# Emission order of the phase script, and the softmax denominator and probability scaling in the attention front stage

A Trainium2 kernel in Tile, reviewed for correctness before it was run.

## The reference

~~~python
import math
import jax, jax.numpy as jnp
from jax import lax
import numpy as np
D_MODEL = 1024
BATCH = 1
SEQ = 1024
DEPTH = 1
D_MIX = D_MODEL
HEAD_DIM = 64
D_ATTN = D_MIX // 2
D_CONV = D_MIX - D_ATTN
N_HEADS = D_ATTN // HEAD_DIM
N_KV_HEADS = 2
GQA_GROUP = N_HEADS // N_KV_HEADS
D_KV = N_KV_HEADS * HEAD_DIM
WINDOW = 128
BLOCK = WINDOW
CONV_WIDTH = 31
N_BUCKETS = 32
MAX_DISTANCE = 128
D_FF = 2816
FFN_CONV_WIDTH = 3
LN_EPS = 1e-5
DEEPNORM_ALPHA = (2.0 * DEPTH) ** 0.25
DEEPNORM_BETA = (8.0 * DEPTH) ** -0.25
Q_END = D_ATTN
K_END = Q_END + D_KV
V_END = K_END + D_KV
A_END = V_END + D_CONV
D_IN = A_END + D_CONV
kernel_name = "hybrid_swa_sink_conformer_convffn_deepnorm"
def layer_norm(x, g, b):
    xf = x.astype(jnp.float32)
    mu = jnp.mean(xf, axis=-1, keepdims=True)
    var = jnp.mean(jnp.square(xf - mu), axis=-1, keepdims=True)
    y = (xf - mu) * lax.rsqrt(var + LN_EPS)
    return (y * g.astype(jnp.float32) + b.astype(jnp.float32)).astype(x.dtype)
def rms_norm(x, g):
    xf = x.astype(jnp.float32)
    y = xf * lax.rsqrt(jnp.mean(jnp.square(xf), axis=-1, keepdims=True) + LN_EPS)
    return (y * g.astype(jnp.float32)).astype(x.dtype)
def causal_depthwise_conv(x, w, b):
    k, c = w.shape
    y = lax.conv_general_dilated(
        x, w[:, None, :].astype(x.dtype), window_strides=(1,), padding=[(k - 1, 0)],
        dimension_numbers=("NWC", "WIO", "NWC"), feature_group_count=c)
    return y + b
def t5_causal_bucket(n):
    max_exact = N_BUCKETS // 2
    nf = jnp.maximum(n, max_exact).astype(jnp.float32)
    large = max_exact + (jnp.log(nf / max_exact) / math.log(MAX_DISTANCE / max_exact)
                         * (N_BUCKETS - max_exact)).astype(jnp.int32)
    large = jnp.minimum(large, N_BUCKETS - 1)
    return jnp.where(n < max_exact, n, large)
def sliding_window_gqa(q, k, v, sinks, rel_bias_table):
    b, s = q.shape[:2]
    nb = s // BLOCK
    qb = q.reshape(b, nb, BLOCK, N_KV_HEADS, GQA_GROUP, HEAD_DIM)
    def band(t):
        t = t.reshape(b, s, N_KV_HEADS, HEAD_DIM)
        tp = jnp.pad(t, ((0, 0), (BLOCK, 0), (0, 0), (0, 0)))
        tp = tp.reshape(b, nb + 1, BLOCK, N_KV_HEADS, HEAD_DIM)
        return jnp.concatenate([tp[:, :-1], tp[:, 1:]], axis=2)
    kb, vb = band(k), band(v)
    scale = HEAD_DIM ** -0.5
    scores = jnp.einsum("bnqhgd,bnkhd->bhgnqk", qb, kb).astype(jnp.float32) * scale
    qi = jnp.arange(BLOCK)[:, None]
    kj = jnp.arange(2 * BLOCK)[None, :]
    dist = qi + BLOCK - kj
    band_ok = (dist >= 0) & (dist < WINDOW)
    bias = rel_bias_table[t5_causal_bucket(jnp.maximum(dist, 0))]
    bias = bias.astype(jnp.float32).transpose(2, 0, 1).reshape(
        N_KV_HEADS, GQA_GROUP, BLOCK, 2 * BLOCK)
    key_pos = jnp.arange(nb)[:, None] * BLOCK - BLOCK + jnp.arange(2 * BLOCK)[None, :]
    mask = band_ok[None] & (key_pos >= 0)[:, None, :]
    scores = jnp.where(mask, scores + bias[:, :, None], -jnp.inf)
    sink = sinks.astype(jnp.float32).reshape(N_KV_HEADS, GQA_GROUP)[None, :, :, None, None, None]
    m = jnp.maximum(jnp.max(scores, axis=-1, keepdims=True), sink)
    p = jnp.exp(scores - m)
    denom = jnp.sum(p, axis=-1, keepdims=True) + jnp.exp(sink - m)
    probs = (p / denom).astype(v.dtype)
    out = jnp.einsum("bhgnqk,bnkhd->bnqhgd", probs, vb)
    return out.reshape(b, s, D_ATTN)
def conformer_conv_group(a, gate, dw_w, dw_b, ln_g, ln_b):
    h = a * jax.nn.sigmoid(gate)
    h = causal_depthwise_conv(h, dw_w, dw_b)
    h = layer_norm(h, ln_g, ln_b)
    return jax.nn.silu(h)
def hybrid_mixer(x, w_in, b_in, sinks, rel_bias_table, conv_dw_w, conv_dw_b,
                 conv_ln_g, conv_ln_b, attn_out_gain, conv_out_gain, w_out, b_out):
    proj = x @ w_in + b_in
    q, k, v, a, gate = jnp.split(proj, [Q_END, K_END, V_END, A_END], axis=-1)
    y_attn = sliding_window_gqa(q, k, v, sinks, rel_bias_table)
    y_conv = conformer_conv_group(a, gate, conv_dw_w, conv_dw_b, conv_ln_g, conv_ln_b)
    y = jnp.concatenate([rms_norm(y_attn, attn_out_gain),
                         rms_norm(y_conv, conv_out_gain)], axis=-1)
    return y @ w_out + b_out
def conv_ffn(x, w_up, dw_w, dw_b, w_down):
    h = causal_depthwise_conv(x @ w_up, dw_w, dw_b)
    g, u = jnp.split(h, 2, axis=-1)
    return (jax.nn.silu(g) * u) @ w_down
def setup_inputs(seed: int = 0) -> dict:
    key = jax.random.key(seed)
    ks = jax.random.split(key, 24)
    f32 = jnp.float32
    L = DEPTH
    def nrm(k, shape, scale):
        return jax.random.normal(k, shape, f32) * scale
    return {
        "x": nrm(ks[0], (BATCH, SEQ, D_MODEL), 1.0),
        "w_in": nrm(ks[1], (L, D_MODEL, D_IN), D_MODEL ** -0.5),
        "b_in": nrm(ks[2], (L, D_IN), 0.02),
        "attn_sinks": nrm(ks[3], (L, N_HEADS), 1.0),
        "rel_bias_table": nrm(ks[4], (N_BUCKETS, N_HEADS), 0.5),
        "conv_dw_w": nrm(ks[5], (L, CONV_WIDTH, D_CONV), CONV_WIDTH ** -0.5),
        "conv_dw_b": nrm(ks[6], (L, D_CONV), 0.02),
        "conv_ln_g": 1.0 + nrm(ks[7], (L, D_CONV), 0.02),
        "conv_ln_b": nrm(ks[8], (L, D_CONV), 0.02),
        "attn_out_gain": 1.0 + nrm(ks[9], (L, D_ATTN), 0.02),
        "conv_out_gain": 1.0 + nrm(ks[10], (L, D_CONV), 0.02),
        "w_out": nrm(ks[11], (L, D_MIX, D_MODEL), D_MIX ** -0.5 * DEEPNORM_BETA),
        "b_out": nrm(ks[12], (L, D_MODEL), 0.02),
        "ln1_g": 1.0 + nrm(ks[13], (L, D_MODEL), 0.02),
        "ln1_b": nrm(ks[14], (L, D_MODEL), 0.02),
        "w_up": nrm(ks[15], (L, D_MODEL, 2 * D_FF), D_MODEL ** -0.5),
        "ffn_dw_w": nrm(ks[16], (L, FFN_CONV_WIDTH, 2 * D_FF), FFN_CONV_WIDTH ** -0.5),
        "ffn_dw_b": nrm(ks[17], (L, 2 * D_FF), 0.02),
        "w_down": nrm(ks[18], (L, D_FF, D_MODEL), D_FF ** -0.5 * DEEPNORM_BETA),
        "ln2_g": 1.0 + nrm(ks[19], (L, D_MODEL), 0.02),
        "ln2_b": nrm(ks[20], (L, D_MODEL), 0.02),
    }
def reference(x, w_in, b_in, attn_sinks, rel_bias_table, conv_dw_w, conv_dw_b,
              conv_ln_g, conv_ln_b, attn_out_gain, conv_out_gain, w_out, b_out,
              ln1_g, ln1_b, w_up, ffn_dw_w, ffn_dw_b, w_down, ln2_g, ln2_b):
    for l in range(DEPTH):
        mix = hybrid_mixer(x, w_in[l], b_in[l], attn_sinks[l], rel_bias_table,
                           conv_dw_w[l], conv_dw_b[l], conv_ln_g[l], conv_ln_b[l],
                           attn_out_gain[l], conv_out_gain[l], w_out[l], b_out[l])
        x = layer_norm(DEEPNORM_ALPHA * x + mix, ln1_g[l], ln1_b[l])
        ffn = conv_ffn(x, w_up[l], ffn_dw_w[l], ffn_dw_b[l], w_down[l])
        x = layer_norm(DEEPNORM_ALPHA * x + ffn, ln2_g[l], ln2_b[l])
    return x
_first_inputs = setup_inputs
def setup_inputs(seed=0):
    import zlib
    import numpy as np
    out = dict(_first_inputs(seed))
    spreads = {}
    factors = {'attn_sinks': 7.025,
     'conv_dw_b': 4.166,
     'conv_ln_g': 7.132,
     'conv_ln_b': 8.0,
     'attn_out_gain': 8.0,
     'conv_out_gain': 8.0,
     'b_out': 3.63,
     'ln1_b': 2.747,
     'ffn_dw_b': 7.027,
     'ln2_g': 2.835,
     'ln2_b': 2.95}
    for name, (base, spread) in spreads.items():
        noise = np.random.default_rng([zlib.crc32(name.encode()), seed]).standard_normal(out[name].shape)
        drawn = base * np.exp(spread * noise) if base else spread * noise
        out[name] = __import__('jax').numpy.asarray(drawn.astype(out[name].dtype))
    for name, factor in factors.items():
        out[name] = (out[name] * factor).astype(out[name].dtype)
    return out
_narrow_inputs = setup_inputs
def setup_inputs(seed=0):
    out = dict(_narrow_inputs(seed))
    wider = {'conv_ln_g': 4.41,
     'conv_ln_b': 4.1,
     'attn_out_gain': 4.74,
     'conv_out_gain': 4.2,
     'b_out': 4.16,
     'ln2_g': 3.17,
     'ln2_b': 3.19}
    for name, times in wider.items():
        mean = out[name].mean()
        out[name] = (mean + times * (out[name] - mean)).astype(out[name].dtype)
    return out
_drawn_inputs = setup_inputs
def setup_inputs(seed=0):
    import zlib
    import numpy as np
    out = dict(_drawn_inputs(seed))
    spreads = {}
    factors = {}
    for name, (base, spread) in spreads.items():
        noise = np.random.default_rng([zlib.crc32(name.encode()), seed]).standard_normal(out[name].shape)
        drawn = base * np.exp(spread * noise) if base else spread * noise
        out[name] = __import__('jax').numpy.asarray(drawn.astype(out[name].dtype))
    for name, factor in factors.items():
        out[name] = (out[name] * factor).astype(out[name].dtype)
    return out
~~~

## The kernel before

This version passed the check below.

Parts that the change does not touch are left out, as marked.

~~~python
from contextlib import ExitStack
import math
import numpy as np
import concourse.bass as bass
import concourse.tile as tile
from concourse import mybir
from concourse._compat import with_exitstack
F32 = mybir.dt.float32
F32R = mybir.dt.float32r
AF = mybir.ActivationFunctionType
ALU = mybir.AluOpType
P = 128
S = 1024
D = 1024
KT = D // P
NH = 8
HD = 64
DA = 512
W = 128
NB = S // W
HALF = 512
TB = HALF // P
KW = 31
DFF = 2816
NC = DFF // P
NBUCKET = 32
EPS = 1e-5
ALPHA = 2.0 ** 0.25
NEG = -1e30
LINE = 384
GROUP = 2
ALONE = 6
SCRIPT = ('0hx00j0hxixxiiiggacaaaaaaaaaaaaannnCCaaagagCkCqqaaaqqoAAAoA'
          'AAAAoAAoNAlAlNAlAlNAAAAfAfAAOOOfsOsssffLLLLffff')
SKEW = (1, 2, 5)
KOFF = (4, 5)
AHEAD = 1
LNM = (0, 0, 1, 1)
XM = (1, 1)
PT = {'x0': 'AT', 'x1': 'AS', 'glu0': 'AS', 'glu1': 'A', 'kv0': 'A', 'kv1': 'A', 'q0': 'A', 'q1': 'A', 'v0': 'T', 'v1': 'T',
      'joint': 'ATSACSYN',
      'tail': 'T', 'out0': 'A', 'out1': 'A', 'ln0': 'A', 'ln1': 'TCN', 'sum1': 'T', 'up0': 'A', 'up1': 'AY', 'down0': 'SY', 'down1': 'S'}
PS = {'A': 2, 'S': 2, 'T': 1, 'Y': 1, 'C': 1, 'N': 1}
UNIT = 512
BASE = 384
D0 = 74
LANES = {
    'raw': [D0, D0 + 2, D0 + 4], 'wh': [D0 + i for i in range(6, 12)], 'wl': [D0 + i for i in range(12, 17)],
    'z': [D0 + i for i in (17, 18, 19)], 'cy': [D0 + i for i in range(20, 28)], 'p': [D0 + i for i in range(28, 32)],
    'hank': [D0 + i for i in range(28, 32)], 'bias': [D0 + i for i in range(32, 36)], 'sq': [D0 + 36],
    'nsum': [8, 9], 'nz': [10], 'nsq': [48, 49, 50, 51], 'ph': [52, 54],
    'bo': [D0 + 20], 'g1': [D0 + 22], 'b1': [D0 + 20],
    'oh': [16, 17, 18, 19, 20, 21], 'ol': [22, 23, 24, 25, 26, 27], 'or': [28, 30],
    'gh': [40, 41, 42, 43], 'gl': [44, 45, 46, 47],
}
LANES_NORM1 = {'nsum': [44, 45], 'nz': [40], 'nsq': [42, 43, 46, 47]}
LANES_OUT1 = {'bo': [32], 'oh': [48, 49, 50, 51, 52], 'ol': [53, 54, 55, 38, 39], 'or': [34, 36]}
LANES_FFN = {'gh': [D0 + i for i in range(28, 32)], 'gl': [D0 + i for i in range(24, 28)]}
LANES_JOINT = {'z': [D0 + i for i in (17, 18, 19, 36)],
               'ts': [D0 + i for i in (32, 33, 34)], 'u': [D0 + i for i in (20, 21, 22, 23)]}
FREE = [i for a in (0, 1, 2, 3, 5) for i in range(8 * a, 8 * a + 8)]
LANES_END = {'g2': [D0 + 32], 'b2': [D0 + 34], 'wl': [D0 + i for i in range(12, 17)], 'gh': FREE[0:6], 'gl': FREE[6:12], 'dh': FREE[12:24], 'dl': FREE[24:36]}
@with_exitstack
def hybrid_layer_kernel(
    ctx: ExitStack,
    tc: tile.TileContext,
    x, w_in, b_in, attn_sinks, rel_bias_table, conv_dw_w, conv_dw_b,
    conv_ln_g, conv_ln_b, attn_out_gain, conv_out_gain, w_out, b_out,
    ln1_g, ln1_b, w_up, ffn_dw_w, ffn_dw_b, w_down, ln2_g, ln2_b,
    c_mats, c_line, out,
):
    nc = tc.nc
    ps = ctx.enter_context(tc.tile_pool(name="ps", bufs=4, space=bass.MemoryType.PSUM))
    dr = ctx.enter_context(tc.tile_pool(name="dr", bufs=1, space=bass.MemoryType.DRAM))
    lanes = {k: list(v) for k, v in LANES.items()}
    turn = {}
    placed = {}
    def at(byte, shape, dt=F32, tag="t"):
        key = (byte, tuple(shape), dt)
        if key not in placed:
            placed[key] = nc.alloc_sbuf_tensor_at(f"{tag}_{len(placed)}", list(shape), dt, offset=BASE + byte)[:]
        return placed[key]
    def sbt(shape, tag, dt=F32):
        lane = lanes[tag]
        k = turn.get(tag, 0) % len(lane)
        turn[tag] = k + 1
        return at(lane[k] * 4 * UNIT, shape, dt, tag)
    def psA(shape=(P, 512)):
        return ps.tile(list(shape), F32, name="psA", tag="A", bufs=PS["A"])
    def psB(shape=(P, 512), tag="T"):
        return ps.tile(list(shape), F32, name="ps" + tag, tag=tag, bufs=PS[tag])
    ps_turn = {}
    def psk(key, shape=(P, 512)):
        tags = PT[key]
        k = ps_turn[key] = ps_turn.get(key, -1) + 1
        return psB(shape, tags[k % len(tags)])
    def f(ap):
        return ap.bitcast(F32)
    order = mybir.DependencyInfo(mybir.DependencyClass.NoSync, mybir.DependencyReason.DATA)
    last_load = [None]
    last_bulk = [None]
    def chain(first, last):
        if last_bulk[0] is not None:
            tc.add_manual_dep(first.ins, last_bulk[0].ins.name, order, reason="matrix products keep their order")
        last_bulk[0] = last
    last_tap = [None]
    def tap(i):
        if last_tap[0] is not None:
            tc.add_manual_dep(i.ins, last_tap[0].ins.name, order, reason="one convolution tap at a time")
        last_tap[0] = i
    def load(dst, src):
        i = nc.sync.dma_start(out=dst, in_=src).ins
        if last_load[0] is not None:
            tc.add_manual_dep(i, last_load[0].name, order, reason="loads keep their order")
        last_load[0] = i
    tiny = at(111 * 4 * UNIT, [P, 408], F32, "tiny")
    rings, top = {}, [0]
    def ring(tag, w, n):
        if tag not in rings:
            rings[tag] = [top[0], 0, n]
            top[0] += w * n
        r = rings[tag]
        o = r[0] + r[1] % r[2] * w
        r[1] += 1
        return tiny[:, o:o + w]
    HC = 4 * (KW - 1 + HALF)
    def hconv_area(H):
        return at((56 + 8 * H) * 4 * UNIT, [P, 4, KW - 1 + HALF], F32, "hconv")
    def early(o, n, parts=P):
        return at(56 * 4 * UNIT + 4 * (HC + o), [P, n], F32, "early")[0:parts, :]
    const = at(72 * 4 * UNIT, [P, 8 * P], F32, "const")
    ident = const[:, 0:P]
    nc.scalar.dma_start(out=ident, in_=c_mats[0])
    ones = const[:, P:2 * P]
    nc.vector.memset(ones, 1.0 / 512.0)
    ones1 = const[:, 2 * P:3 * P]
    nc.vector.memset(ones1, 1.0)
    par = const[:, 3 * P:6 * P].rearrange("p (i c) -> p i c", c=P)
    carry = const[:, 6 * P:6 * P + 4 * NC].rearrange("p (u t) -> p u t", t=2)
    small = const[:, 6 * P + 4 * NC:]
    mhalf = small[:, 0:4]
    nc.vector.memset(mhalf, -0.5)
    bq8 = small[:, 4:8]
    sink = small[:, 8:16]
    nsink = small[:, 16:24]
    flip = early(0, P)
    nc.scalar.dma_start(out=flip, in_=c_mats[1])
    def r128(ap):
        return ap.rearrange("(r c) -> r c", c=P)
    pr1 = early(1 * P, P)
    pr2 = early(2 * P, P)
    pr3 = early(3 * P, P)
    nc.vector.memset(pr1, 0.0)
    nc.vector.memset(pr2, 0.0)
    nc.vector.memset(pr3, 0.0)
    def head_rows(dst, src):
        for g in range(2):
            nc.scalar.dma_start(
                out=dst[:, g * HD:(g + 1) * HD],
                in_=src[g * 256:(g + 1) * 256].rearrange("(i d) -> i d", d=HD))
    head_rows(pr1[0:4, :], b_in[0:512])
    nc.scalar.dma_start(out=pr1[4:14, :], in_=r128(b_in[512:1792]))
    nc.scalar.dma_start(out=pr1[14:18, :], in_=r128(conv_dw_b))
    nc.scalar.dma_start(out=pr2[0:124, :], in_=conv_dw_w.rearrange("k (r c) -> (k r) c", c=P))
    nc.scalar.dma_start(out=pr1[18:22, :], in_=r128(conv_ln_g))
    nc.scalar.dma_start(out=pr1[22:26, :], in_=r128(conv_ln_b))
    head_rows(pr1[26:30, :], attn_out_gain)
    nc.scalar.dma_start(out=pr1[30:34, :], in_=r128(conv_out_gain))
    nc.scalar.dma_start(out=pr1[34:78, :], in_=r128(ffn_dw_b))
    nc.scalar.dma_start(out=pr1[78:122, :], in_=r128(ffn_dw_w[2]))
    nc.scalar.dma_start(out=pr3[0:88, :], in_=ffn_dw_w[0:2].rearrange("k (r c) -> (k r) c", c=P))
    def parameters():
        tp = psB()
        for i, pr in enumerate((pr1, pr2, pr3)):
            nc.tensor.transpose(out=tp[:, i * P:(i + 1) * P], in_=pr, identity=ident)
        nc.vector.tensor_copy(out=par, in_=tp[:, 0:3 * P].rearrange("p (i c) -> p i c", c=P))
        nc.vector.tensor_scalar(out=bq8, in0=par[:, 0, 0:4], scalar1=-0.125, scalar2=None, op0=ALU.mult)
    def pcol(t, i):
        return par[:, t, i:i + 1]
    bk, bv = pcol(0, 4), pcol(0, 5)
    ba = [pcol(0, 6 + i) for i in range(4)]
    bg = [pcol(0, 10 + i) for i in range(4)]
    cdb = [pcol(0, 14 + i) for i in range(4)]
    clg = [pcol(0, 18 + i) for i in range(4)]
    clb = [pcol(0, 22 + i) for i in range(4)]
    gain = [pcol(0, 26 + i) for i in range(8)]
    fdb = [pcol(0, 34 + i) for i in range(2 * NC)]
    fw = [[pcol(2, i) for i in range(2 * NC)], [pcol(2, 44 + i) for i in range(2 * NC)],
          [pcol(0, 78 + i) for i in range(2 * NC)]]
    def cdw(k, c):
        return pcol(1, k * 4 + c)
    def split_part(part, tags=("wh", "wl")):
        n, m = part.shape[1], part.shape[2]
        h = sbt([P, n, m], tags[0], F32R)
        nc.scalar.copy(out=h, in_=part)
        l = sbt([P, n, m], tags[1], F32R)
        nc.gpsimd.tensor_tensor(out=l, in0=part, in1=f(h), op=ALU.subtract)
        return [h[:, j, :] for j in range(n)], [l[:, j, :] for j in range(n)]
    def split_weights(src_dma, shape=(P, KT, P), tags=("wh", "wl", "raw")):
        raw = sbt(list(shape), tags[2])
        for dst, src in src_dma(raw):
            load(dst, src)
        n = shape[1]
        hs, ls = [], []
        for k in range(2):
            h, l = split_part(raw[:, k * n // 2:(k + 1) * n // 2, :], tags)
            hs += h
            ls += l
        return hs, ls
# ... lines 210 to 246 left out
    def rsqrt_eps(out_, in_, n, tag="rv"):
        v = ring(tag, 4, 4)
        nc.vector.tensor_scalar(out=v[:, 0:n], in0=in_, scalar1=EPS, scalar2=None, op0=ALU.add)
        nc.gpsimd.tensor_tensor(out=out_, in0=v[:, 0:n], in1=mhalf[:, 0:n], op=ALU.pow)
    def row_stats(r):
        st = ring("st", 12, 2).rearrange("p (a b) -> p a b", a=2)
# ... lines 253 to 259 left out
    def layer_norm_rows(r, g, b, H):
# ... lines 261 to 264 left out
        else:
            nc.vector.tensor_scalar(out=r, in0=r, scalar1=mv[:, 0:1], scalar2=rstd, op0=ALU.subtract, op1=ALU.mult)
            nc.gpsimd.tensor_tensor(out=r, in0=r, in1=g, op=ALU.mult)
            nc.vector.tensor_tensor(out=r, in0=r, in1=b, op=ALU.add)
    xT = {}
# ... lines 270 to 278 left out
        return area(2 * i), area(2 * i + 1)
    kt_ = at(36 * 4 * UNIT, [P, 2, S], F32R, "kh")
    kh, kl = kt_[:, 0, :], kt_[:, 1, :]
    def load_x(H):
        (h0, l0), (h1, l1) = pair(2 * H), pair(2 * H + 1)
        xT[H] = ((h0, h1), (l0, l1))
        for t in range(TB):
            xr = sbt([P, D], "raw")
            r0 = (H * TB + t) * P
            load(xr, x[r0:r0 + P, :])
            transpose_split(xr, (h0, h1), (l0, l1), t, "x%d" % H)
            yield
    def glu(H, c):
        xh, xl = [[x_[kt // 4][:, kt % 4, :] for kt in range(KT)] for x_ in xT[H]]
        wa = split_weights(cols(w_in, 768 + c * P))
        pa = psk("glu%d" % H)
        mm3(pa, *wa, xh, xl)
        wg = split_weights(cols(w_in, 1280 + c * P))
        pg = psk("glu%d" % H)
        mm3(pg, *wg, xh, xl)
        sg = sbt([P, HALF], "z")
        nc.scalar.activation(out=sg, in_=pg, func=AF.Sigmoid, bias=bg[c], scale=1.0)
        hc = hconv_area(H)[:, c, :]
        hconv[H, c] = hc
        if H == 0:
            nc.vector.memset(hc[:, 0:KW - 1], 0.0)
        else:
            nc.vector.tensor_copy(out=hc[:, 0:KW - 1], in_=hconv[0, c][:, HALF:HALF + KW - 1])
        nc.vector.scalar_tensor_tensor(out=hc[:, KW - 1:], in0=pa, scalar=ba[c], in1=sg, op0=ALU.add, op1=ALU.mult)
    def proj_kv(H):
        xh, xl = [[x_[kt // 4][:, kt % 4, :] for kt in range(KT)] for x_ in xT[H]]
        w = split_weights(cols(w_in, 512))
        p = psk("kv%d" % H)
        mm3(p, *w, xh, xl)
        kf = sbt([P, HALF], "z")
        nc.scalar.activation(out=kf, in_=p, func=AF.Identity, bias=bk, scale=1.0)
        sl = slice(H * HALF, (H + 1) * HALF)
        nc.scalar.copy(out=kh[:, sl], in_=kf)
        nc.gpsimd.tensor_tensor(out=kl[:, sl], in0=kf, in1=f(kh[:, sl]), op=ALU.subtract)
        w = split_weights(cols(w_in, 640))
        p = psk("kv%d" % H)
        mm3(p, *w, xh, xl)
        vf = sbt([P, HALF], "z")
        nc.scalar.activation(out=vf, in_=p, func=AF.Identity, bias=bv, scale=1.0)
        b = psk("v%d" % H)
        for t in range(TB):
            nc.tensor.transpose(out=b[:, t * P:(t + 1) * P], in_=vf[:, t * P:(t + 1) * P], identity=ident)
        vp_ = []
        for t in range(TB):
            v = at(((32 if H == 0 else 48) + t) * 4 * UNIT, [P, 2, 2, P], F32R, "vpad")
            nc.gpsimd.memset(f(v), 0.0)
            for g in range(2):
                cs = slice(g * HD, (g + 1) * HD)
                src = b[:, t * P + g * HD:t * P + (g + 1) * HD]
                nc.scalar.copy(out=v[:, 0, g, cs], in_=src)
                nc.vector.tensor_tensor(out=v[:, 1, g, cs], in0=src, in1=f(v[:, 0, g, cs]), op=ALU.subtract)
            vp_.append(v)
        vp[H] = vp_
    def proj_q(H):
        xh, xl = [[x_[kt // 4][:, kt % 4, :] for kt in range(KT)] for x_ in xT[H]]
        qh, ql = pair(5 if H == 0 else 0)
        qT[H] = (qh, ql)
        for i in range(4):
            w = split_weights(qcols(i))
            p = psk("q%d" % H)
            mm3(p, *w, xh, xl)
            qf = sbt([P, HALF], "z")
            nc.scalar.activation(out=qf, in_=p, func=AF.Identity, bias=bq8[:, i:i + 1], scale=-0.125)
            nc.scalar.copy(out=qh[:, i, :], in_=qf)
            nc.gpsimd.tensor_tensor(out=ql[:, i, :], in0=qf, in1=f(qh[:, i, :]), op=ALU.subtract)
            yield
    def conv_group(H, c, dst):
        KO = KOFF[H]
        for k in range(KO):
            slot = 2 * (c % 2) if k == 0 else 1
            prod = at(64 * 4 * UNIT + 4 * (HC + slot * HALF), [P, HALF], F32, "cp")
            nc.scalar.mul(out=prod, in_=hconv[H, c][:, k:k + HALF], mul=cdw(k, c))
            if k == 0:
                extra = prod
            else:
                nc.gpsimd.tensor_tensor(out=extra, in0=extra, in1=prod, op=ALU.add)
        total = psB(tag="C")
        for k in range(KW - 1, KO - 1, -1):
            src = hconv[H, c][:, k:k + HALF]
            if k == KW - 1:
                tap(nc.vector.tensor_scalar(out=total, in0=src, scalar1=cdw(k, c), scalar2=cdb[c],
                                            op0=ALU.mult, op1=ALU.add))
            else:
                tap(nc.vector.scalar_tensor_tensor(out=dst if k == KO else total, in0=src, scalar=cdw(k, c),
                                                   in1=total, op0=ALU.mult, op1=ALU.add))
        nc.gpsimd.tensor_tensor(out=dst, in0=dst, in1=extra, op=ALU.add)
    def conv(H):
        cyt[H] = [sbt([P, HALF], "cy") for c in range(4)]
        for c in range(4):
            conv_group(H, c, cyt[H][c])
            yield
    def token_sums(o, sqs):
        for a, b in ((0, 1), (2, 3), (0, 2)):
            nc.gpsimd.tensor_tensor(out=sqs[a], in0=sqs[a], in1=sqs[b], op=ALU.add)
        for t in range(TB):
            nc.tensor.matmul(out=o[:, t:t + 1], lhsT=sqs[0][:, t * P:(t + 1) * P], rhs=ones[:, 0:1],
                             start=True, stop=True)
    def conv_norm(H):
        y = cyt[H]
        mean = psB(tag="N")
        sums = [sbt([P, HALF], "nsum") for _ in range(2)]
        for i in range(2):
            nc.gpsimd.tensor_tensor(out=sums[i], in0=y[2 * i], in1=y[2 * i + 1], op=ALU.add)
        nc.gpsimd.tensor_tensor(out=sums[0], in0=sums[0], in1=sums[1], op=ALU.add)
        nc.tensor.matmul(out=mean, lhsT=ones, rhs=sums[0], start=True, stop=True)
        var = psB((P, 4), "N")
        sqs = []
        for c in range(4):
            nc.vector.tensor_tensor(out=y[c], in0=y[c], in1=mean, op=ALU.subtract)
            sq = sbt([P, HALF], "nsq")
            nc.scalar.square(out=sq, in_=y[c])
            sqs.append(sq)
        yield
        token_sums(var, sqs)
        rstd = ring("crstd", 4, 2)
        rsqrt_eps(rstd, var, 4, "nrv")
        dg = sbt([P, TB, P], "nz")
        for t in range(TB):
            nc.vector.tensor_scalar(out=dg[:, t, :], in0=ident, scalar1=rstd[:, t:t + 1], scalar2=None, op0=ALU.mult)
        rb = psB(tag="N")
        nc.tensor.matmul(out=rb, lhsT=ones1, rhs=dg, start=True, stop=True)
        yield
        yh, yl = [[a[:, c, :] for c in range(4)] for a in pair(1)]
        sqs = []
        for c in range(4):
            nc.vector.tensor_tensor(out=y[c], in0=y[c], in1=rb, op=ALU.mult)
            nc.scalar.activation(out=y[c], in_=y[c], func=AF.Silu, bias=clb[c], scale=clg[c])
            nc.scalar.mul(out=yh[c], in_=y[c], mul=gain[4 + c])
            nc.vector.scalar_tensor_tensor(out=yl[c], in0=y[c], scalar=gain[4 + c], in1=f(yh[c]),
                                           op0=ALU.mult, op1=ALU.subtract)
            sq = sbt([P, HALF], "nsq")
            nc.scalar.square(out=sq, in_=y[c])
            sqs.append(sq)
        ms = psB((P, 4), "N")
        token_sums(ms, sqs)
        s = ring("sC", 4, 2)
        rsqrt_eps(s, ms, 4, "nrv")
        yC[H] = (yh, yl)
        sC[H] = s
        yield
    def attn(H):
        bias = bias_t[0]
        s = ring("sA", 4, 2)
        sA[H] = s
        yp, pts, phs, sqs, sms = {}, {}, {}, {}, {}
        units = [(t, g, pr) for t in range(TB) for g in range(2) for pr in range(2)]
        def front(u):
            t, g, pr = u
            b = H * TB + t
            qh, ql = [a[:, :, t * P:(t + 1) * P] for a in qT[H]]
            gs = slice(g * HD, (g + 1) * HD)
            k0 = max(b - 1, 0) * P
            ks = slice(k0, k0 + 2 * P)
            lo = P if b == 0 else 0
            nk = 2 * P - lo
            sc = psB((P, 2, 2 * W), "S")
            pt = sbt([P, 2, 2 * W], "p")
            if pr == 0:
                sms[t, g] = ring("sm", 12, 4)
            m, es, den = [sms[t, g][:, 4 * k:4 * k + 4] for k in range(3)]
            for i in range(2):
                for n, (a, c) in enumerate(((qh, kh), (qh, kl), (ql, kh))):
                    nc.tensor.matmul(out=sc[:, i, :], lhsT=a[gs, 2 * pr + i, :], rhs=c[gs, ks],
                                     start=n == 0, stop=n == 2)
            h0 = g * 4 + pr * 2
            for i in range(2):
                h, j = h0 + i, 2 * pr + i
                nc.vector.tensor_tensor_reduce(
                    out=pt[:, i, lo:], in0=sc[:, i, 0:nk], in1=bias[h0 // 2][:, i, lo:], op0=ALU.add, op1=ALU.min,
                    scale=1.0, scalar=nsink[:, h:h + 1], accum_out=m[:, j:j + 1])
            if pr == 1:
                nc.vector.tensor_tensor(out=es, in0=sink[:, g * 4:g * 4 + 4], in1=m, op=ALU.add)
            for i in range(2):
                h, j = h0 + i, 2 * pr + i
                nc.scalar.activation(out=pt[:, i, lo:], in_=pt[:, i, lo:], func=AF.Exp, bias=m[:, j:j + 1],
                                     scale=-1.0, accum_out=den[:, j:j + 1])
            pts[u] = pt
            if pr == 1:
                nc.scalar.activation(out=es, in_=es, func=AF.Exp)
                nc.vector.tensor_tensor(out=den, in0=den, in1=es, op=ALU.add)
                nc.vector.reciprocal(out=den, in_=den)
                for j in range(4):
                    q = pts[t, g, j // 2][:, j % 2, lo:]
                    nc.gpsimd.tensor_scalar(out=q, in0=q, scalar1=den[:, j:j + 1], scalar2=1.0,
                                            op0=ALU.mult, op1=ALU.mult)
        def mid(u):
            b = H * TB + u[0]
            pt = pts.pop(u)
            tb = psB((P, 2, 2 * P))
            pT = sbt([P, 2, 2, 2 * P], "ph", F32R)
            k0 = 1 if b == 0 else 0
            for kb in range(k0, 2):
                for i in range(2):
                    nc.tensor.transpose(out=tb[:, kb, i * P:(i + 1) * P], in_=pt[:, i, kb * P:(kb + 1) * P],
                                        identity=ident)
            nc.scalar.copy(out=pT[:, 0, k0:2, :], in_=tb[:, k0:2, :])
            nc.vector.tensor_tensor(out=pT[:, 1, k0:2, :], in0=tb[:, k0:2, :], in1=f(pT[:, 0, k0:2, :]),
                                    op=ALU.subtract)
            phs[u] = pT
        def back(u):
            t, g, pr = u
            b = H * TB + t
            if (g, pr) == (0, 0):
                yp[t] = psB(tag="Y")
            pT = phs.pop(u)
            ph, pl = pT[:, 0], pT[:, 1]
            o = yp[t][:, pr * 2 * P:(pr + 1) * 2 * P]
            k0 = 1 if b == 0 else 0
            for kb in range(k0, 2):
                kblk = b - 1 + kb
                vh, vl = [vp[kblk // TB][kblk % TB][:, i, g, :] for i in range(2)]
                first = g == 0 and pr == 0 and kb == k0
                last = g == 1 and pr == 1 and kb == 1
                nc.tensor.matmul(out=o, lhsT=vh, rhs=ph[:, kb, :], start=first, stop=False)
                nc.tensor.matmul(out=o, lhsT=vh, rhs=pl[:, kb, :], start=False, stop=False)
                nc.tensor.matmul(out=o, lhsT=vl, rhs=ph[:, kb, :], start=False, stop=last)
            if (g, pr) == (1, 1):
                yh, yl = [a[:, :, t * P:(t + 1) * P] for a in qT[H]]
                yv = yp[t].rearrange("p (i q) -> p i q", q=P)
                for i in range(4):
                    nc.scalar.mul(out=yh[:, i], in_=yv[:, i], mul=gain[i])
                for i in range(4):
                    nc.vector.scalar_tensor_tensor(out=yl[:, i], in0=yv[:, i], scalar=gain[i], in1=f(yh[:, i]),
                                                   op0=ALU.mult, op1=ALU.subtract)
                sq = sbt([P, HALF], "sq")
                nc.scalar.square(out=sq, in_=yp[t])
                for w in (2 * P, P):
                    nc.gpsimd.tensor_tensor(out=sq[:, 0:w], in0=sq[:, 0:w], in1=sq[:, w:2 * w], op=ALU.add)
                sqs[t] = sq
                yA[b] = (yh, yl)
        def tail(t):
            ms = psk("tail", (P, 4))
            nc.tensor.matmul(out=ms[:, 0:1], lhsT=sqs[t][:, 0:P], rhs=ones[:, 0:1], start=True, stop=True)
            rsqrt_eps(s[:, t:t + 1], ms[:, 0:1], 1)
        n = len(units)
        m0, b0, t0 = SKEW
        for k in range(n + t0):
            if k < n:
                front(units[k])
            if 0 <= k - m0 < n:
                mid(units[k - m0])
            if 0 <= k - b0 < n:
                back(units[k - b0])
            if k >= t0 and (k - t0) % 4 == 3:
                tail((k - t0) // 4)
            yield
    def wout_rows(c0, q0):
        def g(raw):
            r = []
            for j in range(4):
                c = c0 + j
                if c < 4:
                    for k in range(2):
                        rows = slice(k * 256 + c * HD, k * 256 + (c + 1) * HD)
                        r.append((raw[k * HD:(k + 1) * HD, j, :], w_out[rows, q0:q0 + 256]))
            if c0 >= 4:
                r = [(raw, w_out[c0 * P:(c0 + 4) * P, q0:q0 + 256].rearrange("(c p) n -> p c n", p=P))]
            return r
        return g
    def split_wout(c0, q0):
        return split_weights(wout_rows(c0, q0), (P, 4, 256), ("oh", "ol", "or"))
    cyt = {}
    bias_t = {}
    def out_proj(H):
        ych, ycl = yC[H]
        bo = bcast_row(b_out, "bo")
        for t in range(TB):
            b = H * TB + t
            a = at((56 + 2 * b) * 4 * UNIT, [P, D], F32, "acc")
            acc[b] = a
            load(a, x[b * P:(b + 1) * P, :])
            if XM[H]:
                nc.vector.scalar_tensor_tensor(out=a, in0=a, scalar=ALPHA, in1=bo, op0=ALU.mult, op1=ALU.add)
            else:
                nc.scalar.mul(out=a, in_=a, mul=ALPHA)
                nc.gpsimd.tensor_tensor(out=a, in0=a, in1=bo, op=ALU.add)
        for q in range(4):
            wa = split_wout(0, q * 256)
            wc = split_wout(4, q * 256)
            for t in range(TB):
                b = H * TB + t
                cs = slice(q * 256, (q + 1) * 256)
                yah, yal = yA[b]
                ts_ = slice(t * P, (t + 1) * P)
                pa = psk("out%d" % H, (P, 2, 256))
                m = []
                for c in range(4):
                    m.append(nc.tensor.matmul(out=pa[:, 0, :], lhsT=yah[:, c, :], rhs=wa[0][c], start=c == 0, stop=False))
                    m.append(nc.tensor.matmul(out=pa[:, 0, :], lhsT=yah[:, c, :], rhs=wa[1][c], start=False, stop=False))
                    m.append(nc.tensor.matmul(out=pa[:, 0, :], lhsT=yal[:, c, :], rhs=wa[0][c], start=False, stop=c == 3))
                for c in range(4):
                    m.append(nc.tensor.matmul(out=pa[:, 1, :], lhsT=ych[c][:, ts_], rhs=wc[0][c], start=c == 0, stop=False))
                    m.append(nc.tensor.matmul(out=pa[:, 1, :], lhsT=ych[c][:, ts_], rhs=wc[1][c], start=False, stop=False))
                    m.append(nc.tensor.matmul(out=pa[:, 1, :], lhsT=ycl[c][:, ts_], rhs=wc[0][c], start=False, stop=c == 3))
                if H == 0:
                    chain(m[0], m[-1])
                a = acc[b][:, cs]
                nc.vector.scalar_tensor_tensor(out=a, in0=pa[:, 0, :], scalar=sA[H][:, t:t + 1], in1=a,
                                               op0=ALU.mult, op1=ALU.add)
                nc.vector.scalar_tensor_tensor(out=a, in0=pa[:, 1, :], scalar=sC[H][:, t:t + 1], in1=a,
                                               op0=ALU.mult, op1=ALU.add)
            yield
    def ln1(H, g, b):
        (h0, l0), (h1, l1) = [pair(i) for i in ((2, 3) if H == 0 else (4, 6))]
        xh, xl = (h0, h1), (l0, l1)
        x1T[H] = (xh, xl)
        for t in range(TB):
            a = acc[H * TB + t]
            layer_norm_rows(a, g, b, H)
            banks = transpose_split(a, xh, xl, t, "ln%d" % H)
            nc.scalar.mul(out=a, in_=a, mul=ALPHA)
            if H == 1:
                other_sums(t, *[b.rearrange("p (k t) -> p k t", t=P) for b in banks])
            yield
    def up_branch(H, u):
        xh, xl = [[x_[kt // 4][:, kt % 4, :] for kt in range(KT)] for x_ in x1T[H]]
        w = split_weights(cols(w_up, u * P))
        p = psk("up%d" % H)
        mm3(p, *w, xh, xl)
        z = sbt([P, HALF], "z")
        nc.scalar.activation(out=z, in_=p, func=AF.Identity, bias=fdb[u], scale=fw[2][u])
        if H == 0:
            nc.vector.tensor_copy(out=carry[:, u, :], in_=p[:, HALF - 2:HALF])
        nc.vector.scalar_tensor_tensor(out=z[:, 1:], in0=p[:, 0:HALF - 1], scalar=fw[1][u], in1=z[:, 1:],
                                       op0=ALU.mult, op1=ALU.add)
        nc.vector.scalar_tensor_tensor(out=z[:, 2:], in0=p[:, 0:HALF - 2], scalar=fw[0][u], in1=z[:, 2:],
                                       op0=ALU.mult, op1=ALU.add)
        if H == 1:
            nc.vector.scalar_tensor_tensor(out=z[:, 0:1], in0=carry[:, u, 1:2], scalar=fw[1][u], in1=z[:, 0:1],
                                           op0=ALU.mult, op1=ALU.add)
            nc.vector.scalar_tensor_tensor(out=z[:, 0:2], in0=carry[:, u, :], scalar=fw[0][u], in1=z[:, 0:2],
                                           op0=ALU.mult, op1=ALU.add)
        return z
    def up(H, c):
        zg = up_branch(H, c)
        nc.scalar.activation(out=zg, in_=zg, func=AF.Silu)
        zu = up_branch(H, NC + c)
        nc.vector.tensor_tensor(out=zu, in0=zu, in1=zg, op=ALU.mult)
        gh, gl = sbt([P, HALF], "gh", F32R), sbt([P, HALF], "gl", F32R)
        nc.scalar.copy(out=gh, in_=zu)
        nc.vector.tensor_tensor(out=gl, in0=zu, in1=f(gh), op=ALU.subtract)
        return gh, gl
    def wdown(c, tags=("wh", "wl", "raw")):
        return split_weights(lambda raw: [(raw.rearrange("p k m -> p (k m)"), w_down[c * P:(c + 1) * P, :])],
                             (P, 2, HALF), tags)
    def down(H, gs, ws, after=None, key=None, together=1):
        units = [(t, ch) for t in range(TB) for ch in range(2)]
        n = len(gs)
        for u0 in range(0, len(units), together):
            block = units[u0:u0 + together]
            p = [psk(key or "down%d" % H) for _ in block]
            m = []
            for j in range(n):
                gh, gl = gs[j]
                for o, (t, ch) in zip(p, block):
                    tsl = slice(t * P, (t + 1) * P)
                    wh, wl = [w[ch] for w in ws[j]]
                    m.append(nc.tensor.matmul(out=o, lhsT=gh[:, tsl], rhs=wh, start=j == 0, stop=False))
                    m.append(nc.tensor.matmul(out=o, lhsT=gh[:, tsl], rhs=wl, start=False, stop=False))
                    m.append(nc.tensor.matmul(out=o, lhsT=gl[:, tsl], rhs=wh, start=False, stop=j == n - 1))
# ... lines 644 to 712 left out
    def conv3(src, u, before):
        z = sbt([P, HALF], "z")
        nc.scalar.activation(out=z, in_=src, func=AF.Identity, bias=fdb[u], scale=fw[2][u])
        nc.vector.scalar_tensor_tensor(out=z[:, 1:], in0=src[:, 0:HALF - 1], scalar=fw[1][u], in1=z[:, 1:],
                                       op0=ALU.mult, op1=ALU.add)
# ... lines 718 to 725 left out
    def gated(zg, zu, o):
        nc.scalar.activation(out=o, in_=zg, func=AF.Silu)
        nc.vector.tensor_tensor(out=o, in0=zu, in1=o, op=ALU.mult)
        gh, gl = sbt([P, HALF], "gh", F32R), sbt([P, HALF], "gl", F32R)
# ... lines 730 to 732 left out
    def joint_up(c):
# ... lines 734 to 740 left out
        def tsum(x0, x1):
            t = sbt([P, 4, P], "ts")
            nc.gpsimd.tensor_tensor(out=t, in0=x0, in1=x1, op=ALU.subtract)
            return t
        def prod(n, b):
# ... lines 746 to 798 left out
    def finish_last(H, t, g, b):
# ... lines 800 to 804 left out
        c0, c1 = slice(0, 512), slice(512, D)
        nc.scalar.activation(out=a[:, c1], in_=a[:, c1], func=AF.Identity, bias=shift, scale=rstd)
        nc.vector.scalar_tensor_tensor(out=a[:, c0], in0=a[:, c0], scalar=mv[:, 0:1], in1=g[:, c0],
                                       op0=ALU.subtract, op1=ALU.mult)
# ... lines 809 to 828 left out
    def rel_line():
# ... lines 830 to 833 left out
        nc.scalar.dma_start(out=tab[0:NBUCKET, :], in_=rel_bias_table)
        nc.scalar.dma_start(out=sink, in_=attn_sinks.partition_broadcast(P))
        nc.vector.tensor_scalar(out=nsink, in0=sink, scalar1=-1.0, scalar2=None, op0=ALU.mult)
        lps = psB()
        nc.tensor.matmul(out=lps[0:NH, 0:LINE], lhsT=tab, rhs=oneh, start=True, stop=True)
        line = early(4 * P + LINE + NH, LINE, NH)
        nc.vector.tensor_scalar(out=line, in0=lps[0:NH, 0:LINE], scalar1=-1.0, scalar2=None, op0=ALU.mult)
        dline = dr.tile([NH, LINE], F32, name="dline")
# ... lines 842 to 850 left out
    def rel_spread(hank):
        bias = []
        for h2 in range(NH // 2):
            bp = psB()
            nc.tensor.matmul(out=bp, lhsT=flip, rhs=hank[h2], start=True, stop=True)
            bias.append(sbt([P, 2, 2 * W], "bias"))
            nc.scalar.copy(out=bias[h2].rearrange("p h k -> p (h k)"), in_=bp)
        return bias
    def glus(H):
        for c in range(4):
# ... lines 861 to 893 left out
    parameters()
    for k in SCRIPT:
        if k == 'c':
            drain(steps[k])
# ... lines 898 to 910 left out
_INS = ['x', 'w_in', 'b_in', 'attn_sinks', 'rel_bias_table', 'conv_dw_w', 'conv_dw_b', 'conv_ln_g', 'conv_ln_b',
# ... lines 912 to 925 left out
def kernel(**inputs):
# ... lines 927 to 932 left out
    for name in _INS + ['c_mats', 'c_line']:
# ... lines 934 to 942 left out
        args.append(nc.dram_tensor(f"in_{name}", a.shape, mybir.dt.from_np(a.dtype), kind="ExternalInput").ap())
    args.append(nc.dram_tensor("out_0", (S, D), F32, kind="ExternalOutput").ap())
    nc.alloc_sbuf_tensor("held", [P, (BASE - 384) // 4 + 111 * UNIT + 408], F32)
# ... lines 946 to 950 left out
~~~

## The change

The change re-times the hybrid layer. The second half's GLU, its convolution and its key/value projection move to later points of `SCRIPT`, so that they fill gaps around the two attention passes, and the first FFN work starts before the last convolution-norm step. In `front`, the sink term becomes one ScalarE exponential per head with the row's minimum as bias. The probabilities are now normalised by ScalarE instead of GpSimd, which relieves GpSimd; the change to the sink term removes a VectorE add from the softmax chain.

~~~diff
--- before.py
+++ after.py
@@ -29,10 +29,10 @@
 NEG = -1e30
 LINE = 384
 GROUP = 2
 ALONE = 6
-SCRIPT = ('0hx00j0hxixxiiiggacaaaaaaaaaaaaannnCCaaagagCkCqqaaaqqoAAAoA'
-          'AAAAoAAoNAlAlNAlAlNAAAAfAfAAOOOfsOsssffLLLLffff')
+SCRIPT = ('0hx00j0hxixxiiiacaaaaaaaaaaaaannnaaagaggqqgaaaqkqoAAAoAAAA'
+          'AoACCCCAoAllllAANAAAANAAfNfAOOOfsOsssffLLLLffff')
 SKEW = (1, 2, 5)
 KOFF = (4, 5)
 AHEAD = 1
 LNM = (0, 0, 1, 1)
@@ -450,23 +450,21 @@
                 h, j = h0 + i, 2 * pr + i
                 nc.vector.tensor_tensor_reduce(
                     out=pt[:, i, lo:], in0=sc[:, i, 0:nk], in1=bias[h0 // 2][:, i, lo:], op0=ALU.add, op1=ALU.min,
                     scale=1.0, scalar=nsink[:, h:h + 1], accum_out=m[:, j:j + 1])
-            if pr == 1:
-                nc.vector.tensor_tensor(out=es, in0=sink[:, g * 4:g * 4 + 4], in1=m, op=ALU.add)
             for i in range(2):
                 h, j = h0 + i, 2 * pr + i
                 nc.scalar.activation(out=pt[:, i, lo:], in_=pt[:, i, lo:], func=AF.Exp, bias=m[:, j:j + 1],
                                      scale=-1.0, accum_out=den[:, j:j + 1])
+                nc.scalar.activation(out=es[:, j:j + 1], in_=sink[:, h:h + 1], func=AF.Exp, bias=m[:, j:j + 1],
+                                     scale=1.0)
             pts[u] = pt
             if pr == 1:
-                nc.scalar.activation(out=es, in_=es, func=AF.Exp)
                 nc.vector.tensor_tensor(out=den, in0=den, in1=es, op=ALU.add)
                 nc.vector.reciprocal(out=den, in_=den)
                 for j in range(4):
                     q = pts[t, g, j // 2][:, j % 2, lo:]
-                    nc.gpsimd.tensor_scalar(out=q, in0=q, scalar1=den[:, j:j + 1], scalar2=1.0,
-                                            op0=ALU.mult, op1=ALU.mult)
+                    nc.scalar.mul(out=q, in_=q, mul=den[:, j:j + 1])
         def mid(u):
             b = H * TB + u[0]
             pt = pts.pop(u)
             tb = psB((P, 2, 2 * P))
~~~

## The check

The check is the build for the chip, then a run in the instruction-level simulator with its race detector on. The run must end, and the outputs must be finite and agree with the reference within bounds. The ways it can end:

A. it passes
B. a data race: two accesses to the same memory (SBUF, PSUM or DRAM) that nothing orders, a PSUM bank conflict among them
C. a semaphore race: a wait that different increments can meet, or an increment or clear that is not ordered with a wait and can change what the wait sees
D. deadlock or hang: instructions wait on each other for ever, whether the build finds the cycle, the simulator stops, or the run times out
E. NaN or inf turns up in an output or on the way
F. wrong values: finite, but they differ from the reference by more than the check allows
G. a read of memory that was never written or still holds another tile's data, or an access out of bounds
H. the build refuses the kernel: no space, an operand or instruction that the hardware rules do not allow, or a check of the builder such as low-precision accumulation
I. the chip stops the program with an error

## The review, before the run

**Softmax algebra: safe.** Scores and bias are negated, so `m` is minus the row maximum, the sink included. The old code formed `sink + m` and then took Exp. The new code takes Exp of `sink[:, h:h+1]` with `bias=m[:, j:j+1]`, `scale=1.0`. Since `h = g*4 + j`, the column is the same. ScalarE applies a per-partition bias before the function (the Trainium skill, "ScalarE: Activation LUTs").

All four `es` and `den` columns exist before the add under `pr == 1`. The in-place `nc.scalar.mul` on `q` uses the same form as the existing `mul=gain[i]` calls. It is emitted before `mid` of either unit, because `SKEW[0]` is 1.

**Small buffers: safe.** `sm` has four 12-column slots, one per `(t, g)`, and each is dead after its `pr == 1` front. `p` has four lanes, and each is read one step later.

**Fixed SBUF addresses under the new order.**
- `out_proj(0)` puts `oh/ol/or` in slots 16–31 (`xT[1]`) and `acc[0..3]` in 56–63 (`hconv[0]`). All four `g`, four `q` and the `k` precede the first `o`: safe.
- `vp[1]` takes 48–51, which is `nsq` of the first norm. `k` follows `nnn`: safe.
- `conv(1)` reads `hconv[1]` (64–68) and writes D0+24..27. `CCCC` precedes `N` and `O`: safe.
- `yC[1]` overwrites `yC[0]` in `pair(1)` at the third `N`, after the fourth `o`: safe.
- `ln1(0)` writes 16–31 after the last `o`: safe.
- The first `f` now precedes the third `N`. With the default `gh/gl` lanes, a first group of two chunks takes 40, 41, 44, 45, while that `N` step writes `nsq` in 42, 43, 46, 47. This is disjoint. If `LANES_FFN` were already active, `gl` would overwrite `cyt[1]` at D0+24 before it is normalised. The lines that switch lanes are not shown, so a risk of wrong values remains.

**PSUM: safe.** `rb` (tag N, one buffer) lives from the second `N` to the third. Only `A`, `A`, `f` come between, and the half-0 FFN uses tags A, S and Y. `yp[3]` is finished at k=17, before any `f` can want Y. Slot and order edges all point backwards in program order, so no cycle appears.

**Step counts: the doubtful place.** `attn` yields once per `k in range(n + t0)`, that is 16 + 5 = 21 steps. `tail` runs at k = 8, 12, 16 and 20, so `tail(3)` needs the 21st advance.
- Old script, `A`: 4 in the first string and 17 in the second, 21 in all.
- New script, `A`: `oAAAoAAAA` gives 7. `AoACCCCAoAllllAANAAAANAAfNfA` gives 1+1+1+1+2+4+2+1 = 13. The total is 20.
- Lower-case `a` is still 21. `C`, `N`, `n`, `q`, `g`, `o`, `l`, `f`, `O`, `L` and `s` keep their old counts.

With 20 advances the last `A` before `OOO` is k=19, which does nothing. `tail(3)` for half 1 has then not been emitted when `out_proj(1)` uses `scalar=sA[H][:, t:t+1]` at t=3.

That column belongs to the second `sA` ring slot in `tiny`. Only `rsqrt_eps(s[:, t:t+1], ...)` writes it, and rings do not overlap. It would hold the simulator's NaN fill. The NaN multiplies `pa[:, 0, :]` into `acc[7]`, then passes through the layer norm and the FFN to the output.

A drain at the end of the script would come too late. Only a drain of attention before the first `O`, in the unseen part of the driver loop, would save it. The visible driver drains only `'c'`, and the old script's exact 21 suggests one advance per letter.

The place that deserves the least trust is the number of `A` letters before `OOO`.

**Races: unlikely.** The new ScalarE writes to `es` and `q` go through the same tracked tensors as before.

Chances: A 31%, B 3%, C 1%, D 3%, E 37%, F 9%, G 13%, H 2%, I 1%.

Forecast: E

## The result

The version read memory that it had not written, or went out of bounds.

~~~text
RuntimeError: Attempt to read data for sbuf tensor tiny_0_60 (id: 7) accessed memory that's uninitialized
~~~

## The repair

A later version passed the same check. Against the failing version:

~~~diff
--- before.py
+++ after.py
@@ -24,20 +24,20 @@
 DFF = 2816
 NC = DFF // P
 NBUCKET = 32
 EPS = 1e-5
 ALPHA = 2.0 ** 0.25
 NEG = -1e30
 LINE = 384
 GROUP = 2
 ALONE = 6
-SCRIPT = ('0hx00j0hxixxiiiacaaaaaaaaaaaaannnaaagaggqqgaaaqkqoAAAoAAAA'
-          'AoACCCCAoAllllAANAAAANAAfNfAOOOfsOsssffLLLLffff')
+SCRIPT = ('0hx00j0hxixxiiiacaaaaaaaaaaaaannnaaagaggqqgaaaqkqoAAAoAAAAA'
+          'oACCCCAoAllllAANAAAANAAfNfAAOOOfsOsssffLLLLffff')
 SKEW = (1, 2, 5)
 KOFF = (4, 5)
 AHEAD = 1
 LNM = (0, 0, 1, 1)
 XM = (1, 1)
 PT = {'x0': 'AT', 'x1': 'AS', 'glu0': 'AS', 'glu1': 'A', 'kv0': 'A', 'kv1': 'A', 'q0': 'A', 'q1': 'A', 'v0': 'T', 'v1': 'T',
       'joint': 'ATSACSYN',
       'tail': 'T', 'out0': 'A', 'out1': 'A', 'ln0': 'A', 'ln1': 'TCN', 'sum1': 'T', 'up0': 'A', 'up1': 'AY', 'down0': 'SY', 'down1': 'S'}
 PS = {'A': 2, 'S': 2, 'T': 1, 'Y': 1, 'C': 1, 'N': 1}
~~~

## Why

**The fault.** The new `SCRIPT` has one capital `A` too few before the first capital `O`. `attn` yields once per trip of `for k in range(n + t0)`. There, `n` is 4 × 2 × 2 = 16 units, and `t0` is 5 from `SKEW = (1, 2, 5)`. A half of attention therefore needs 21 advances, k = 0 to 20.

`tail` runs where `k >= t0 and (k - t0) % 4 == 3`, which is k = 8, 12, 16 and 20. So `tail(3)` comes only with the 21st advance. At k = 19 nothing is emitted: no unit is left for `front`, `mid` or `back`, and (19 − 5) % 4 is 2.

**Counting `A` before the first `O`.**
- Version before: 3 + 1 in the first string, then 4 + 2 + 1 + 1 + 1 + 1 + 4 + 1 + 2 = 17. The total is 21, and it passed.
- Failing version: 3 + 4 in the first string, then 1 + 1 + 1 + 1 + 2 + 4 + 2 + 1 = 13. The total is 20.
- Repair: 3 + 5 in the first string, then 1 + 1 + 1 + 2 + 4 + 2 + 2 = 13. The total is 21, and it passed.

**How the message arises.** `s = ring("sA", 4, 2)` hands each half four columns of `tiny`. Column t is written only by `rsqrt_eps(s[:, t:t + 1], ms[:, 0:1], 1)` in `tail(t)`. With 20 advances the second half's column 3 has no writer ahead of `out_proj(1)`.

The first advance of `out_proj(1)` covers `q` = 0 for all four t. At t = 3 it reads `scalar=sA[H][:, t:t+1]`. `ring("sA", 4, 2)` gives the two halves separate slots, so nothing from the first half lies under that column.

The tool names `tiny_0_60`. `at` builds names as `f"{tag}_{len(placed)}"`, and `tiny` is the first call, so `tiny_0` fits this area. The message does not name a column.

**The repair.** Joined, the two strings of the repair differ from the failing ones in one place: `fNfAOOO` becomes `fNfAAOOO`. The other `A` has merely crossed the line break in the source, from the start of the second string to the end of the first.

The added `A` is the 21st advance. It emits `tail(3)` before `out_proj(1)`, so the column is written and the read depends on that write. This is a cure: the missing mean-square and power are now computed, and the check is not bypassed.

**What has nothing to do with it.** The repair leaves `front` as the change made it. The per-head sink exponential into `es[:, j:j + 1]` and `nc.scalar.mul(out=q, in_=q, mul=den[:, j:j + 1])` also live on `tiny` columns, yet the repaired version passes with them. The moved `g`, `k`, `C`, `l` and `f` letters stay where the change put them as well.

**Not settled.** Most of the driver loop is left out, so "one letter, one advance" and the pairing of `A` and `O` with `attn(1)` and `out_proj(1)` are inferred from the counts. Whether `tail(3)` was emitted later or never in the failing version is also open. In both cases the read comes first in code order.

## On a chip

It would do harm on a chip too. By the code, the attention part of the second half's last block (rows 896 to 1023) would be scaled by whatever bytes the `sA` column held, and no instruction in the code shown would notice. What never-written SBUF holds on a chip is stated by nothing shown.

## The review in hindsight

The review found the cause. The deciding step was the advance count: "that is 16 + 5 = 21 steps", set against an `A` total of 20. From there it went to the unwritten column read by `scalar=sA[H][:, t:t+1]` at t=3.

It then chose E, with G at 13%, so the forecast letter was wrong. The step that went astray was: "It would hold the simulator's NaN fill. The NaN multiplies `pa[:, 0, :]` into `acc[7]`, then passes through the layer norm and the FFN to the output." That assumed the run would go on past the read and that the fault would first show as a NaN value. The review had itself established that nothing writes the column before the read. A VectorE read of SBUF never written is case G in its own right, and it comes before any value computed from it.

The 31% left on a pass rested on a possible drain of attention in the unseen driver. The review stated that openly.

## What to carry to other kernels

When a script or schedule string advances generators, count each letter against the generator's number of yields up to its first consumer, not only over the whole script. In a skewed pipeline the last advance can be the only one that writes a result, even when the advance before it emits nothing. When the finding is a VectorE read of SBUF with no earlier write, expect this simulator to report the uninitialised read itself before any NaN reaches an output.
